# A change to a kernel

A Trainium2 kernel in Tile. Each change is traced through the code before it is run; then its result is given, and at the end why.

## The inputs

From the reference program:

~~~python
D_MODEL = 1024
BATCH = 1
SEQ = 1024
DEPTH = 2
GRID_W = 64
CTX_LEN = 256
HEAD_DIM = 64
ATTN_HEADS = 8
ATTN_KV_HEADS = 2
ATTN_GROUP = ATTN_HEADS // ATTN_KV_HEADS
ATTN_WIDTH = ATTN_HEADS * HEAD_DIM
KV_WIDTH = ATTN_KV_HEADS * HEAD_DIM
ATTN_SCALE = HEAD_DIM ** -0.5
Q_BLOCK = 128
ROPE_THETA = 10000.0
HYENA_WIDTH = 256
HYENA_ORDER = 2
SHORT_CONV = 3
FILTER_BANDS = 16
FILTER_EMB = 1 + 2 * FILTER_BANDS
FILTER_HIDDEN = 64
HYENA_TARGET = 1e-2
HYENA_FAST_DECAY_PCT = 0.3
HYENA_SLOW_DECAY_PCT = 1.5
HYENA_MIN_DECAY = math.log(HYENA_TARGET) / HYENA_SLOW_DECAY_PCT
HYENA_MAX_DECAY = math.log(HYENA_TARGET) / HYENA_FAST_DECAY_PCT
GLA_HEADS = 4
GLA_DK = 32
GLA_DV = 64
GLA_K_WIDTH = GLA_HEADS * GLA_DK
GLA_V_WIDTH = GLA_HEADS * GLA_DV
GLA_GATE_RANK = 16
GLA_GATE_TAU = 16.0
GLA_CHUNK = 64
MIX_WIDTH = ATTN_WIDTH + HYENA_WIDTH + GLA_V_WIDTH
FFN_HIDDEN = -(-8 * D_MODEL // (3 * 256)) * 256
N_MOD = 6
NORM_EPS = 1e-6
IN_WIDTH = sum(IN_SPLITS)
~~~

The reference program's inputs, by name, type and shape:

~~~text
x: float32 [1, 1024, 1024]
c: float32 [1, 1024]
ctx: float32 [1, 256, 1024]
c_ctx: float32 [1024]
ada_w: float32 [2, 1024, 6144]
ada_b: float32 [2, 6144]
norm1_g: float32 [2, 1024]
w_in: float32 [2, 1024, 2336]
q_norm_g: float32 [2, 64]
k_norm_g: float32 [2, 64]
hy_conv_w: float32 [2, 3, 768]
hy_conv_b: float32 [2, 768]
filt_w1: float32 [2, 33, 64]
filt_b1: float32 [2, 64]
filt_w2: float32 [2, 64, 64]
filt_b2: float32 [2, 64]
filt_w3: float32 [2, 64, 1024]
filt_freq: float32 [2, 64]
hy_bias: float32 [2, 2, 256]
gla_gate_w: float32 [2, 2, 16, 128]
gla_gate_b: float32 [2, 2, 128]
out_norm_g: float32 [2, 1024]
w_out: float32 [2, 1024, 1024]
norm2_g: float32 [2, 1024]
ffn_w1: float32 [2, 1024, 2816]
ffn_w3: float32 [2, 1024, 2816]
ffn_w2: float32 [2, 2816, 1024]
final_norm_g: float32 [1024]
~~~

## The kernel

This version passes the check below. Parts that the changes do not touch are left out, as marked.

~~~python
import math
from contextlib import ExitStack
import numpy as np
import concourse.bass as bass
import concourse.tile as tile
from concourse import mybir
F32 = mybir.dt.float32
F32R = mybir.dt.float32r
BF16 = mybir.dt.bfloat16
U32 = mybir.dt.uint32
AF = mybir.ActivationFunctionType
ALU = mybir.AluOpType
AX = mybir.AxisListType
P = 128
D = 1024
KC = D // P
NLAT, NCTX = 1024, 256
NTOK = NLAT + NCTX
BLK = [(0, 512), (512, 512), (1024, 256)]
DEPTH = 2
HID = 2816
NHC = HID // P
EPS = 1e-6
TWO_PI = 2.0 * math.pi
MAGIC = 1.5 * 2.0 ** 23
C_Q, C_K, C_V, C_HY, C_GQ, C_GK, C_GV, C_GR, C_GF = 0, 512, 640, 768, 1536, 1664, 1792, 2048, 2304
R_ADAB, R_N1, R_N2, R_CW, R_CB, R_HB, R_GB, R_ON, R_END = 0, 48, 56, 64, 82, 88, 92, 94, 102
def _round12(a):
    b = np.asarray(a, np.float32).view(np.uint32).astype(np.uint64)
    b = (b + 0x7FF + ((b >> 12) & 1)) & ~np.uint64(0xFFF)
    return b.astype(np.uint32).view(np.float32)
def _hilo(m):
    m = np.asarray(m, np.float64)
    hi = _round12(m.astype(np.float32))
    lo = _round12((m - hi).astype(np.float32))
    return hi, lo
def _pk(m):
    t, k = m.shape
    return np.stack([x.reshape(t // P, P, k).transpose(1, 0, 2).reshape(P, -1) for x in _hilo(m)])
# ... lines 40 to 59 left out
    def half(L):
        k, s = np.arange(L // 2), np.arange(L // 2)
        return np.cos(np.pi * (2 * k[None] + 1) * (2 * s[:, None] + 1) / (2 * L))
# ... lines 63 to 69 left out
    for L in (1024, 512, 256):
# ... lines 71 to 92 left out
OFF = {}
_o = 0
for _n, _w in (("n1024", 2048), ("n512", 512), ("n256", 128), ("cc", 128), ("cs", 128), ("icc", 128), ("ics", 128)):
    OFF[_n] = _o
    _o += _w
DFT_W = _o
class Builder:
    def __init__(self, tc, A, out, dbg=None):
        self.tc, self.nc, self.A, self.out = tc, tc.nc, A, out
        self.dbg = dbg or {}
        self.uid = 0
        self.epoch = None
    def nm(self, s):
        self.uid += 1
        return f"{s}_{self.uid}"
    def dump(self, name, ap):
        if name in self.dbg:
            self.nc.sync.dma_start(out=self.dbg[name], in_=ap)
    def pool(self, name, bufs=1, **kw):
        return self.tc.tile_pool(name=self.nm(name), bufs=bufs, **kw)
    def t(self, pool, shape, dt, tag, bufs=None):
        kw = {} if bufs is None else {"bufs": bufs}
        return pool.tile(shape, dt, name=self.nm(tag), tag=tag, **kw)
    def ps(self, role=None):
        role = self.role if role is None else role
        if role is None:
            role = self.cyc[self.nps % len(self.cyc)]
            self.nps += 1
        banks = self.banks[role]
        self.turn[role] = (self.turn[role] + 1) % len(banks)
        return self.psum.tile([P, 512], F32, name=self.nm("ps"), tag=f"ps{banks[self.turn[role]]}", bufs=1)
    def roles(self, *banks):
        self.banks, self.turn = banks, [-1] * len(banks)
    def act_table(self, name):
        if self.epoch is not None:
            self.epoch.__exit__(None, None, None)
        ins = self.nc.scalar.preload_act_table_set(name)
        self.tc.keep_in_program_order(ins)
        self.epoch = self.tc.issue_after(getattr(ins, "ins", ins))
        self.epoch.__enter__()
    def mm(self, out, w, x, start, stop):
        self.nc.tensor.matmul(out, w, x, start=start, stop=stop)
    def mm3(self, out, w, x, start, stop):
        self.mm(out, w[0], x[0], start, False)
        self.mm(out, w[0], x[1], False, False)
        self.mm(out, w[1], x[0], False, stop)
    def tr(self, out, in_, n=P):
        self.nc.tensor.transpose(out, in_, self.ident[:n, :n])
    def lo(self, eng, out, x, hi):
        eng.tensor_tensor(out=out, in0=x, in1=hi.bitcast(F32), op=ALU.subtract)
# ... lines 143 to 155 left out
    def setup(self, es):
        nc, tc, A = self.nc, self.tc, self.A
        self.role, self.nps, self.cyc = None, 0, (0, 1, 2, 3)
        self.roles((0, 1), (2, 3), (4, 5), (6, 7))
        self.psum = es.enter_context(tc.tile_pool(name="psum", bufs=8, space=bass.MemoryType.PSUM))
        self.const = es.enter_context(tc.tile_pool(name="const", bufs=1, side="right"))
        self.dram = es.enter_context(tc.tile_pool(name="dram", bufs=1, space=bass.MemoryType.DRAM))
        cp = self.const
        k = self.t(cp, [P, 2 * P + 19], F32, "shapes")
        nc.sync.dma_start(out=k, in_=A["c_k"])
        self.ident, self.blk, self.rot = k[:, 0:P], k[:, P:2 * P], k[:, 2 * P:]
        self.silc = self.t(cp, [P, KC, 2], F32, "silc")
        self.sel = self.t(cp, [P, 2, 2], F32, "sel")
        nc.gpsimd.memset(self.sel, 0.0)
        for w in range(2):
            nc.gpsimd.memset(self.sel[:, w, w:w + 1], 1.0)
        self.ones = self.t(cp, [P, P], F32, "ones")
        nc.gpsimd.memset(self.ones, 1.0)
        self.onesd = self.t(cp, [P, P], F32, "onesd")
        nc.gpsimd.memset(self.onesd, 1.0 / D)
        self.epsb = self.t(cp, [P, 1], F32, "epsb")
        nc.gpsimd.memset(self.epsb, EPS)
        self.vecs = self.t(cp, [P, 2, R_END], F32, "vecs")
        self.fvec = self.t(cp, [P, 3], F32, "fvec")
        self.fng = self.t(cp, [P, 8], F32, "fng")
        self.vec = [self.vecs[:, l] for l in range(DEPTH)]
        self.mod = [self.t(cp, [P, 48, 2], F32, f"mod{l}") for l in range(DEPTH)]
        d = self.dram
        self.hy_d = self.t(d, [6, P, NTOK], F32, "hy_d")
# ... lines 185 to 196 left out
    def vectors(self, vp):
        nc, A = self.nc, self.A
        for srcs in ((("c", None, 8), ("c_ctx", None, 8), ("filt_b1", None, 1), ("filt_b2", None, 1), ("filt_freq", None, 1),
# ... lines 200 to 211 left out
            ps = self.ps()[:, :r]
            self.tr(ps, raw[:r], r)
            if "c" in at:
                nc.scalar.activation(self.silc.rearrange("p k w -> p w k"), ps[:, 0:16].rearrange("p (w k) -> p w k", w=2), AF.Silu)
                nc.vector.tensor_copy(self.fvec, ps[:, 16:19])
                nc.vector.tensor_scalar_mul(self.fng, ps[:, at["final_norm_g"]:at["final_norm_g"] + 8], -0.5)
            for n, dst, cnt in srcs:
                if dst is not None:
                    o = ps[:, at[n]:at[n] + 2 * cnt].rearrange("p (l c) -> p l c", l=2)
                    nc.vector.tensor_scalar_mul(self.vecs[:, :, dst:dst + cnt], o, -0.5 if n == "out_norm_g" else 1.0)
    def ada_mod(self, l, part, c0, rows, ps):
        nc = self.nc
        m0, n = c0 // P, rows.shape[1] // P
        for m in range(n):
            self.tr(ps[:, 2 * m:2 * m + 2], rows[:, m * P:(m + 1) * P], 2)
        r = R_ADAB + part * 8 + m0
        b = self.vec[l][:, r:r + n].unsqueeze(2).to_broadcast([P, n, 2])
        nc.vector.tensor_tensor(out=self.mod[l][:, part * 8 + m0:part * 8 + m0 + n, :],
                                in0=ps[:, :2 * n].rearrange("p (a b) -> p a b", b=2), in1=b, op=ALU.add)
    def ada_pe(self, l, part, wp):
        nc = self.nc
        ps = [self.ps(), self.ps()]
        for k in range(KC):
            raw = self.t(wp, [P, D], F32, "ada", 3)
            nc.sync.dma_start(out=raw, in_=self.A["ada_w"][l, k * P:(k + 1) * P, part * D:(part + 1) * D])
            for i in range(2):
                self.mm(ps[i][:2], self.silc[:, k, :], raw[:, i * 512:(i + 1) * 512], k == 0, k == KC - 1)
        for i in range(2):
            rows = self.t(wp, [2, 512], F32, "adar", 1)
            nc.scalar.copy(rows, ps[i][:2])
            self.ada_mod(l, part, i * 512, rows, ps[i])
    def ada_dve(self, l, part, half, wp, accs=1):
        nc = self.nc
        acc = self.t(wp, [P, 2, 512], F32, "adaacc", accs)
        c0 = half * 512
        for k in range(KC):
            raw = self.t(wp, [P, 512], F32, "adv", 2)
            nc.sync.dma_start(out=raw, in_=self.A["ada_w"][l, k * P:(k + 1) * P, part * D + c0:part * D + c0 + 512])
            for w in range(2):
                s = self.silc[:, k, w:w + 1]
                if k == 0:
                    nc.vector.tensor_scalar(out=acc[:, w], in0=raw, scalar1=s, scalar2=None, op0=ALU.mult)
                else:
                    nc.vector.scalar_tensor_tensor(out=acc[:, w], in0=raw, scalar=s, in1=acc[:, w], op0=ALU.mult, op1=ALU.add)
        def finish():
            ps = self.ps()
            for w in range(2):
                self.mm(ps[:2], self.sel[:, w], acc[:, w], w == 0, w == 1)
            rows = self.t(wp, [2, 512], F32, "adar", 1)
            nc.scalar.copy(rows, ps[:2])
            self.ada_mod(l, part, c0, rows, ps)
        return finish
    def norm_scale(self, l, which):
        nc = self.nc
        sc = self.mod[l][:, (1 if which == 1 else 4) * 8:(1 if which == 1 else 4) * 8 + 8, :]
        g = self.vec[l][:, (R_N1 if which == 1 else R_N2):(R_N1 if which == 1 else R_N2) + 8]
        a = self.t(self.const, [P, 8, 2], F32, f"nsc{l}{which}")
        nc.vector.tensor_scalar(out=a, in0=sc, scalar1=-0.5, scalar2=-0.5, op0=ALU.mult, op1=ALU.add)
        nc.vector.tensor_tensor(out=a, in0=a, in1=g.unsqueeze(2).to_broadcast([P, 8, 2]), op=ALU.mult)
        return a
    def inv_rms(self, h, n, tp):
        nc = self.nc
        acc = self.t(tp, [P, 512], F32, "nacc", 1)[:, :n]
# ... lines 275 to 281 left out
        ps = self.ps()[:, :n]
        self.mm(ps, self.onesd, acc, True, True)
        return self.rsqrt(tp, ps, n, "nr", EPS)
    def norm_u(self, h, u, n, scale, shift, tp):
        nc = self.nc
        r = self.inv_rms(h, n, tp)
        for k in range(KC):
            x = self.t(tp, [P, 512], F32, "nx", 2)[:, :n]
            nc.vector.scalar_tensor_tensor(out=x, in0=h[:, k, :], scalar=scale[:, k:k + 1], in1=r, op0=ALU.mult, op1=ALU.mult)
            nc.scalar.activation(u[:, 0, k, :], x, AF.Identity, bias=shift[:, k:k + 1])
            nc.vector.scalar_tensor_tensor(out=u[:, 1, k, :], in0=x, scalar=shift[:, k:k + 1], in1=u[:, 0, k, :].bitcast(F32),
                                           op0=ALU.add, op1=ALU.subtract)
    def load_w(self, wp, src, n, lo_eng=None, bufs=None, raws=None):
        nc = self.nc
        raw = self.t(wp, [P, KC, P], F32, "raw", raws)
        nc.sync.dma_start(out=raw[:, :, :n], in_=src.rearrange("(k p) c -> p k c", p=P))
        hl = self.t(wp, [P, 2, KC, P], F32R, "hl", bufs)
        self.split(raw[:, :, :n], hl[:, 0, :, :n], hl[:, 1, :, :n], lo_eng)
        return hl
    def split(self, raw, hi, lo, lo_eng=None):
        self.nc.scalar.copy(hi, raw)
        self.lo(lo_eng or self.nc.gpsimd, lo, raw, hi)
    def load_h(self, hp, xp):
        nc, A = self.nc, self.A
        self.h = [self.t(hp, [P, KC, n], F32, f"h{b}") for b, (o, n) in enumerate(BLK)]
        def load(tci):
            src = A["x"][0, tci * P:(tci + 1) * P] if tci < 8 else A["ctx"][0, (tci - 8) * P:(tci - 7) * P]
            x = self.t(xp, [P, D], F32, "x", 3)
            nc.sync.dma_start(out=x, in_=src)
            return x
# ... lines 312 to 338 left out
        nc, A = self.nc, self.A
# ... lines 340 to 359 left out
    def load_dft(self, hp):
        dft = self.t(hp, [P, 2, DFT_W], F32R, "dft", 1)
        for s in range(2):
            self.nc.gpsimd.dma_start(out=dft[:, s], in_=self.A["c_dft"][s])
        return dft
    def filter_body(self, l, kinds, fp, dft):
        nc, A = self.nc, self.A
        def pg():
            return self.t(fp, [P, 1024], F32, "pg", 4)
        X = self.t(fp, [P, NTOK], F32R, "X", 1)
        for kind in kinds:
# ... lines 371 to 375 left out
            self.lo(nc.vector, X[64:P, t0:t0 + n], raw[64:P, :n], X[64:P, t0:t0 + n])
        def times(job):
            order, hf, kind, W1, W2 = job
            n, t0 = (NLAT, 0) if kind == "l" else (NCTX, NLAT)
# ... lines 380 to 411 left out
            return out + [(0, f)]
        def spectra(job, levels):
            order, hf, kind = job[:3]
            dst, q = (self.sp_d[l] if kind == "l" else self.spc_d)[order, hf], 0
# ... lines 416 to 444 left out
        for order in range(2):
# ... lines 446 to 462 left out
    def start(self, hp, sp, tp):
        x = self.load_h(hp, sp)
        next(x)
        mlp = self.filter_mlp(sp, tp)
        next(mlp)
        self.vectors(sp)
        for _ in mlp:
            pass
        self.act_table("natural_log_exp_and_others")
        for _ in x:
            pass
        self.ada_pe(0, 1, sp)
        for i in range(2):
            self.ada_dve(0, 0, i, sp)()
    def phase1(self, l):
        nc, A = self.nc, self.A
        last = l == DEPTH - 1
        W = A["w_in"][l]
        with ExitStack() as es:
            u = []
            up = es.enter_context(self.pool("u", reuse_waits="tile"))
            wc = self.pool("w1a", 2, side="right" if l == 0 else "left", reuse_waits="tile")
            wp = wc.__enter__()
            if l == 0:
                hp = self.hpool.__enter__()
            with ExitStack() as st:
                tp = st.enter_context(self.pool("n1", reuse_waits="tile"))
                if l == 0:
                    self.start(hp, st.enter_context(self.pool("start")), tp)
# ... lines 492 to 501 left out
            self.hpool.__exit__(None, None, None)
            fc = self.pool("filt", reuse_waits="tile")
            fp = fc.__enter__()
            self.cyc = (0, 1)
# ... lines 506 to 508 left out
            self.cyc = (2, 3)
            tpc = self.pool("t1", 2, side="right", reuse_waits="tile")
            tp = tpc.__enter__()
            def fm(wp, c0, blocks, evict, n=P, raws=None):
                hl = self.load_w(wp, W[:, c0:c0 + n], n, raws=raws)
                for b in blocks:
                    ps = self.ps()[:n, :BLK[b][1]]
                    for k in range(KC):
                        self.mm3(ps, (hl[:, 0, k, :n], hl[:, 1, k, :n]), (u[b][:, 0, k, :], u[b][:, 1, k, :]), k == 0, k == KC - 1)
                    evict(b, ps)
# ... lines 519 to 526 left out
                def ev(b, ps, x=x):
                    nc.scalar.copy(x[:, pos[b]:pos[b] + BLK[b][1]], ps)
# ... lines 529 to 543 left out
                def evr(b, ps, g=g, e=e):
                    o, n = BLK[b]
                    gb = g[:, o:o + n]
                    self.log_sigmoid(e[:, o:o + n], gb, ps)
                    nc.scalar.activation(gb, gb, AF.Exp)
                    nc.vector.tensor_tensor(out=gb, in0=ps, in1=gb, op=ALU.mult)
# ... lines 550 to 553 left out
                def evqk(b, ps, x=x, scale=scale):
                    o, n = BLK[b]
                    nc.scalar.activation(x[:, o:o + n], ps, AF.Copy, scale=scale)
# ... lines 557 to 563 left out
            if last:
                wc.__exit__(None, None, None)
            self.kvp = self.pool("kvp", 1, side="right", reuse_waits="tile")
            kvp = self.kvp.__enter__()
            self.V = [self.t(kvp, [P, 10, 64], F32, f"V{j}") for j in range(2)]
            self.gsc = self.t(kvp, [P, 2, 3, 10], F32, "gsc")
            wp = es.enter_context(self.pool("w1", 2, reuse_waits="tile"))
            with self.pool("t1g", 2, reuse_waits="tile") as tp:
                self.gla_prep(l, last, W, wp, tp, u)
            with self.pool("t1q", 2, reuse_waits="tile") as tp:
                self.qkv(l, last, W, wp, tp, u)
    def load_tm(self, wp, srcs):
# ... lines 576 to 587 left out
    def tm(self, u, hl, n, tci):
        b, o = min(tci // 4, 2), (tci % 4) * P
        ps = self.ps()[:, :n]
        for k in range(KC):
            x = (u[b][:, 0, k, o:o + P], u[b][:, 1, k, o:o + P])
            self.mm(ps, x[0], hl[:, 0, k, :n], k == 0, False)
            self.mm(ps, x[0], hl[:, 1, k, :n], False, False)
            self.mm(ps, x[1], hl[:, 0, k, :n], False, k == KC - 1)
        return ps
    def log_sigmoid(self, e, out, ps, m=None, b=None):
        nc = self.nc
        nc.scalar.activation(e, ps, AF.Abs, bias=0.0 if b is None else b)
        nc.scalar.activation(e, e, AF.Exp, scale=-1.0)
        nc.scalar.activation(e, e, AF.Ln, bias=1.0)
        if b is None:
            nc.vector.scalar_tensor_tensor(out=out, in0=ps, scalar=0.0, in1=e, op0=ALU.min, op1=ALU.subtract)
        else:
            nc.vector.tensor_scalar(out=m, in0=ps, scalar1=b, scalar2=0.0, op0=ALU.add, op1=ALU.min)
            nc.vector.tensor_tensor(out=out, in0=m, in1=e, op=ALU.subtract)
    def gla_prep(self, l, last, W, wp, tp, u):
        nc, A = self.nc, self.A
# ... lines 609 to 638 left out
        for d in range(2):
# ... lines 640 to 645 left out
            G = self.t(tp, [P, NTOK], F32, "t5", 3)
# ... lines 647 to 663 left out
            E = self.t(tp, [P, NTOK], F32, "t5", 3)
# ... lines 665 to 669 left out
            nc.sync.dma_start(out=self.gk_d[d], in_=G)
    def qkv(self, l, last, W, wp, tp, u):
        nc, A = self.nc, self.A
        rope = self.t(tp, [P, 8, 2, 64], F32, "rope", 1)
# ... lines 674 to 686 left out
        def heads(ps, nh, which, tci, out, scale):
# ... lines 688 to 708 left out
            nc.vector.tensor_tensor(out=out, in0=x, in1=y, op=ALU.add)
        def feature_major(xs, dst, c0):
            n = len(xs) * P
            ps = self.ps()[:, :n]
            for j, x in enumerate(xs):
                self.tr(ps[:, j * P:(j + 1) * P], x)
            f = self.t(tp, [P, 512], F32, "hf")[:, :n]
            nc.scalar.copy(f, ps)
            nc.sync.dma_start(out=dst[:, c0 * P:c0 * P + n], in_=f)
# ... lines 718 to 728 left out
        for half in range(2):
            hl, n = self.load_tm(wp, [W[:, C_Q + half * 256:C_Q + half * 256 + 256]])
            for b, (o, n) in enumerate(BLK[:2] if last else BLK):
# ... lines 732 to 737 left out
                for pr in range(2):
                    feature_major([q[:, 2 * pr:2 * pr + 2].rearrange("p h f -> p (h f)") for q in qs], self.qT_d[2 * half + pr], o // P)
    def headnorm(self, tp, o, chunk, b0, n, l, v=None, gate=None):
        nc = self.nc
        if v is None:
            sq = self.t(tp, [P, 512], F32, "hn")[:, :n]
            nc.scalar.activation(sq, o, AF.Square)
            v = self.ps()[:, :n]
            self.mm(v, self.blk, sq, True, True)
            r = self.rsqrt(tp, v, n, "hr", EPS)
        else:
            r = self.rsqrt(tp, v, n, "hr")
        y = self.t(tp, [P, 512], F32, "hyo")[:, :n]
        nc.vector.scalar_tensor_tensor(out=y, in0=o, scalar=self.vec[l][:, R_ON + chunk:R_ON + chunk + 1], in1=r, op0=ALU.mult, op1=ALU.mult)
        if gate is not None:
            nc.gpsimd.tensor_tensor(out=y, in0=y, in1=gate, op=ALU.mult)
        nc.sync.dma_start(out=self.y_d[chunk][:, b0:b0 + n], in_=y)
# ... lines 755 to 768 left out
    def attn_q(self, ap, h, ops, b):
# ... lines 770 to 773 left out
        raw = self.t(ap, [P, 512], F32, "qd", 3)[:, :n]
# ... lines 775 to 778 left out
        Z = self.zt[self.nz % 4]
# ... lines 780 to 783 left out
        kb = BLK if b < 2 else BLK[2:]
# ... lines 785 to 790 left out
        ps = self.ps(0)[:, :n]
# ... lines 792 to 795 left out
    def attn_o(self, ap, ops, b, Q):
# ... lines 797 to 799 left out
        X = self.ps(2)[:, :n]
        k0 = 0 if b < 2 else 8
        acc = [[None, None], [None, None]]
# ... lines 803 to 826 left out
    def attention(self, l, last, ap, np_):
        nc = self.nc
        self.zt = [self.t(ap, [P, 4, 65], F32, f"zt{i}", 1) for i in range(4)]
        self.nz = 0
        for z in self.zt:
            nc.gpsimd.memset(z, 0.0)
        blks = [0, 1] if last else [0, 1, 2]
        for kvh in range(2):
            ops = self.attn_kv(ap, kvh)
            for pr in range(2):
                for b in blks:
                    n = BLK[b][1]
                    h0 = kvh * 4 + pr * 2
                    Q = [self.attn_q(ap, h0 + j, ops, b) for j in range(2)]
                    X, acc = self.attn_o(ap, ops, b, Q)
                    ps = self.ps(2)[:, :n]
                    parts = [[a for a in acc[j] if a is not None] for j in range(2)]
                    for i in range(len(parts[0])):
                        for j in range(2):
                            self.mm(ps[64 * j:64 * j + 64], self.ones[:, :64], parts[j][i], i == 0, i == len(parts[0]) - 1)
                    ot = self.t(ap, [P, 512], F32, "ao", 2)[:, :n]
                    nc.vector.tensor_copy(ot, X)
                    sq, e = (self.t(ap, [P, 512], F32, "sq", 2)[:, :n] for _ in range(2))
                    nc.scalar.activation(sq, ot, AF.Square)
                    nc.scalar.activation(e, ps, AF.Square, scale=math.sqrt(EPS))
                    v = self.ps(2)[:, :n]
                    self.mm(v, self.blk, sq, True, True)
                    nc.vector.tensor_tensor(out=e, in0=v, in1=e, op=ALU.add)
                    self.headnorm(np_, ot, h0 // 2, BLK[b][0], n, l, v=e)
    def hyena(self, l, last, hp, np_, dft):
        nc = self.nc
        self.nmy = 5
        jobs = [("l", NLAT, 0)] + ([] if last else [("c", NCTX, NLAT)])
        for kind, n, t0 in jobs:
            for hf in range(2):
                z = self.t(hp, [P, 1024], F32, "pg", 5)[:, :n]
                nc.sync.dma_start(out=z, in_=self.hy_d[hf][:, t0:t0 + n])
                for order in range(2):
                    self.hyena_conv(l, kind, n, t0, order, hf, z, dft, hp)
                    yield
                for o in range(0, n, 512):
                    m = min(512, n - o)
                    self.headnorm(np_, z[:, o:o + m], 4 + hf, t0 + o, m, l)
    def halves(self, s, L, tile):
        nc = self.nc
        d, c = tile(L), tile(L)
        nc.gpsimd.tensor_tensor(out=c, in0=s[:, 0:L], in1=s[:, L:2 * L], op=ALU.add)
        nc.vector.tensor_tensor(out=d, in0=s[:, 0:L], in1=s[:, L:2 * L], op=ALU.subtract)
        return d, c
    def fold(self, f, d, L, cyc):
        nc = self.nc
        h = L // 2
        a, b = d[:, 0:h], d[:, h:L]
        if cyc:
            nc.vector.tensor_tensor(out=f[:, 0:h], in0=a, in1=b[:, ::-1], op=ALU.add)
            nc.vector.tensor_tensor(out=f[:, h:L], in0=a, in1=b[:, ::-1], op=ALU.subtract)
        else:
            nc.vector.tensor_tensor(out=f[:, 0:h], in0=a, in1=b[:, ::-1], op=ALU.subtract)
            nc.vector.tensor_tensor(out=f[:, h:L], in0=a[:, ::-1], in1=b, op=ALU.add)
    def mat(self, dft, nm, i, c0, w, cols):
        o = OFF[nm] + i * w + c0
        return dft[:, 0, o:o + cols], dft[:, 1, o:o + cols]
    def groups(self, levels):
        return [[x] for x in levels[:-2]] + [levels[-2:]]
    def transform(self, group, dft, hp):
        nc = self.nc
        chunks = [(L, j, f) for L, f in group for j in range(max(L, 256) // 256)]
        x = {}
        for c in range(0, len(chunks), 2):
            ps = self.ps()
            for i, (L, j, f) in enumerate(chunks[c:c + 2]):
                h = (L or 256) // 2
                self.tr(ps[:, i * 256:i * 256 + P], f[:, j * P:(j + 1) * P])
                self.tr(ps[:, i * 256 + P:i * 256 + 256], f[:, h + j * P:h + (j + 1) * P])
            m = self.t(hp, [P, 2, 512], F32R, "my", self.nmy)
            nc.scalar.copy(m[:, 0], ps)
            self.lo(nc.vector, m[:, 1], ps, m[:, 0])
            for i, (L, j, f) in enumerate(chunks[c:c + 2]):
                x[L, j] = m[:, :, i * 256:(i + 1) * 256]
        for c in range(0, len(chunks), 2):
            ps = self.ps()
            for i, (L, k, f) in enumerate(chunks[c:c + 2]):
                o = ps[:, i * 256:(i + 1) * 256]
                if L:
                    nk = L // 256
                    for j in range(nk):
                        self.mm3(o, self.mat(dft, f"n{L}", j, k * P, L // 2, P), (x[L, j][:, 0], x[L, j][:, 1]), j == 0, j == nk - 1)
                else:
                    for half, nm in ((0, "cc"), (1, "cs")):
                        sl = slice(half * P, half * P + P)
                        self.mm3(o[:, sl], self.mat(dft, nm, 0, 0, P, P), (x[L, 0][:, 0, sl], x[L, 0][:, 1, sl]), True, True)
            yield [(L, k) for L, k, f in chunks[c:c + 2]], ps
    def hyena_conv(self, l, kind, n, t0, order, hf, z, dft, hp):
        nc = self.nc
        spec = (self.sp_d[l] if kind == "l" else self.spc_d)[order, hf]
        def sig(L):
            return self.t(hp, [P, L], F32, "pg" if L == 1024 else f"sg{L}", {1024: 5, 512: 5, 256: 8}[L])
        s, levels = z, []
        for L in (1024, 512, 256):
            if L <= n:
                d = s
                if L < n:
                    d, s = self.halves(s, L, sig)
                f = sig(L)
                self.fold(f, d, L, False)
                levels.append((L, f))
        f = sig(256)
        self.fold(f, s, 256, True)
        levels.append((0, f))
        q, outs = 0, []
        for group in self.groups(levels):
            low = len(group) == 2
            L0 = group[0][0]
            nq = 6 if low else L0 // P
            sp = self.t(hp, [P, 8, P], F32, "spec", 3)
            nc.sync.dma_start(out=sp[:, :nq], in_=spec[:, q:q + nq])
            q += nq
            ys = {}
            for pair, ps in self.transform(group, dft, hp):
                pv = ps.rearrange("p (i a c) -> p i a c", i=2, a=2)
                t1 = self.t(hp, [P, 2, 2, P], F32, "t1", 2)
                t2 = self.t(hp, [P, 2, 2, P], F32, "t2", 2)
                if low:
                    h1 = sp[:, 0:4].rearrange("p (i a) c -> p i a c", i=2)
                    h2 = sp[:, 4:6].unsqueeze(2).to_broadcast([P, 2, 2, P])
                else:
                    k = pair[0][1]
                    h = sp[:, 2 * k:2 * k + 4].rearrange("p (i a) c -> p i a c", i=2)
                    h1, h2 = (h[:, :, a:a + 1].to_broadcast([P, 2, 2, P]) for a in range(2))
                nc.vector.tensor_tensor(out=t1, in0=pv, in1=h1, op=ALU.mult)
                nc.vector.tensor_tensor(out=t2, in0=pv[:, :, ::-1], in1=h2, op=ALU.mult)
                nc.gpsimd.tensor_tensor(out=t1[:, :, 0], in0=t1[:, :, 0], in1=t2[:, :, 0], op=ALU.subtract)
                nc.gpsimd.tensor_tensor(out=t1[:, :, 1], in0=t1[:, :, 1], in1=t2[:, :, 1], op=ALU.add)
                y = self.t(hp, [P, 2, 512], F32R, "my", self.nmy)
                t1 = t1.rearrange("p i a c -> p (i a c)")
                nc.scalar.copy(y[:, 0], t1)
                self.lo(nc.gpsimd, y[:, 1], t1, y[:, 0])
                for i, lk in enumerate(pair):
                    ys[lk] = y[:, :, i * 256:(i + 1) * 256]
            if L0 == 1024:
                pc, psn = [self.ps()], [self.ps()]
            else:
                ps = self.ps()
                w = L0 // 2
                pc = [ps[:, 2 * i * w:(2 * i + 1) * w] for i in range(len(group))]
                psn = [ps[:, (2 * i + 1) * w:(2 * i + 2) * w] for i in range(len(group))]
            for i, (L, f) in enumerate(group):
                h = (L or 256) // 2
                nk = h // P
                for half, out in ((0, pc[i]), (1, psn[i])):
                    for k in range(nk):
                        c = self.mat(dft, f"n{L}" if L else ("icc", "ics")[half], k, 0, h, h)
                        y = ys[L, k][:, :, half * P:half * P + P]
                        self.mm(out, y[:, 0], c[0], k == 0, False)
                        self.mm(out, y[:, 0], c[1], False, False)
                        self.mm(out, y[:, 1], c[0], False, k == nk - 1)
            b = self.t(hp, [P, 512], F32, "sg512", 5)
            for i, (L, f) in enumerate(group):
                h = (L or 256) // 2
                o, bi = sig(2 * h), b[:, i * h:(i + 1) * h]
                nc.scalar.copy(bi, psn[i])
                if L:
                    nc.vector.tensor_tensor(out=o[:, 0:h], in0=pc[i], in1=bi[:, ::-1], op=ALU.add)
                    nc.vector.tensor_tensor(out=o[:, h:L], in0=bi, in1=pc[i][:, ::-1], op=ALU.subtract)
                else:
                    nc.vector.tensor_tensor(out=o[:, 0:h], in0=pc[i], in1=bi, op=ALU.add)
                    nc.vector.tensor_tensor(out=o[:, h:2 * h][:, ::-1], in0=pc[i], in1=bi, op=ALU.subtract)
                outs.append((L, o))
        xg = self.t(hp, [P, 1024], F32, "pg", 5)[:, :n]
        nc.sync.dma_start(out=xg, in_=self.hy_d[2 + 2 * order + hf][:, t0:t0 + n])
        c = outs.pop()[1]
        while len(outs) > 1:
            L, o = outs.pop()
            e = sig(2 * L)
            nc.gpsimd.tensor_tensor(out=e[:, L:2 * L], in0=c, in1=o, op=ALU.subtract)
            nc.vector.tensor_tensor(out=e[:, 0:L], in0=c, in1=o, op=ALU.add)
            c = e
        L, o = outs.pop()
        hb = self.vec[l][:, R_HB + order * 2 + hf:R_HB + order * 2 + hf + 1]
        nc.vector.tensor_tensor(out=o[:, :n], in0=o[:, :n], in1=c[:, :n], op=ALU.add)
        nc.vector.scalar_tensor_tensor(out=z, in0=z, scalar=hb, in1=o[:, :n], op0=ALU.mult, op1=ALU.add)
        nc.vector.tensor_tensor(out=z, in0=z, in1=xg, op=ALU.mult)
    def gla(self, l, last, gp, np_):
        nc, A = self.nc, self.A
        mask = self.t(gp, [P, 2, P], U32, "mask", 1)
        nc.sync.dma_start(out=mask.bitcast(F32), in_=A["c_mask"].rearrange("p (d t) -> p d t", d=2))
        hb = self.t(gp, [P, 256], F32, "hb", 1)
        nc.sync.dma_start(out=hb, in_=A["c_hb"])
        v = self.t(gp, [P, 10, 256], F32, "gv", 1)
# ... lines 1016 to 1023 left out
        for d in range(2):
            order = [8, 9] + list(range(8)) if d == 0 else [9, 8] + list(range(7, -1, -1))
            S = None
            for i, c in enumerate(order):
# ... lines 1028 to 1039 left out
                if S is None:
                    S = kv
                else:
# ... lines 1043 to 1045 left out
                    S = S2
# ... lines 1047 to 1055 left out
        for c in (list(range(8)) if last else list(range(10))):
# ... lines 1057 to 1082 left out
            if j == 3 or c == 9:
# ... lines 1084 to 1088 left out
                ot = self.t(gp, [P, 2, 512], F32, "ot", 1)
                yield
    def phase2(self, l):
        last = l == DEPTH - 1
        with ExitStack() as es:
            ap = es.enter_context(self.pool("attn", side="right", reuse_waits="tile"))
            npa = es.enter_context(self.pool("hna", 2, side="right", reuse_waits="tile"))
            np_ = es.enter_context(self.pool("hn", 1, reuse_waits="tile"))
            awp = None if l else es.enter_context(self.pool("adaw", 1, reuse_waits="tile"))
            self.role = 3
            with self.pool("dft", 1, reuse_waits="tile") as dp, self.pool("hy", 1, reuse_waits="tile") as hp:
                dft = self.load_dft(dp)
                for _ in self.hyena(l, last, hp, np_, dft):
                    pass
            with self.pool("gla", 1, reuse_waits="tile") as gp:
                for _ in self.gla(l, last, gp, np_):
                    pass
            self.role = None
            self.attention(l, last, ap, npa)
            fins = [] if l else [self.ada_dve(0, 2, i, awp, 2) for i in range(2)]
            self.role = 3
            for f in fins:
                f()
            self.role = None
        self.kvp.__exit__(None, None, None)
    def phase34(self, l):
        nc, A = self.nc, self.A
        last = l == DEPTH - 1
        blks = [0, 1] if last else [0, 1, 2]
        self.hpool = self.pool("h", 1, side="right", reuse_waits="tile")
        hp = self.hpool.__enter__()
        self.h = [self.t(hp, [P, KC, n], F32, f"h{b}") for b, (o, n) in enumerate(BLK)]
        with ExitStack() as es:
            u = {}
            def norm(b, up, tp):
                w = 0 if b < 2 else 1
                u[b] = self.t(up, [P, 2, KC, BLK[b][1]], F32R, f"u{b}")
                self.norm_u(self.h[b], u[b], BLK[b][1], a[:, :, w], self.mod[l][:, 24:32, w], tp)
            up0 = es.enter_context(self.pool("u20", reuse_waits="tile"))
            with ExitStack() as e3:
                yp = e3.enter_context(self.pool("y", 2, reuse_waits="tile"))
                wo = e3.enter_context(self.pool("wo", 8, reuse_waits="tile"))
                wp = e3.enter_context(self.pool("w3", 1, reuse_waits="tile"))
                awp = None if l else e3.enter_context(self.pool("adaw", 1, reuse_waits="tile"))
                tp = e3.enter_context(self.pool("n2", reuse_waits="tile"))
                ws = []
                for m in range(8):
# ... lines 1136 to 1168 left out
                if fin:
                    fin()
            up = es.enter_context(self.pool("u2", reuse_waits="tile"))
            wp = es.enter_context(self.pool("w4", 2, reuse_waits="tile"))
            weights = {}
            def load(m):
                if m >= NHC:
                    return
                c = slice(m * P, (m + 1) * P)
                w1 = self.load_w(wp, A["ffn_w1"][l][:, c], P, bufs=3)
                w3 = self.load_w(wp, A["ffn_w3"][l][:, c], P, bufs=3)
                weights[m] = w1, w3
            load(0)
            with self.pool("n2", reuse_waits="tile") as tp:
                for b in blks[1:]:
                    norm(b, up, tp)
            self.act_table("silu_and_others")
            gp = es.enter_context(self.pool("g", 2, reuse_waits="tile"))
            nt = NLAT if last else NTOK
            ada = [] if last else [(p, i) for p in range(6) for i in range(2)]
            awp = None if last else es.enter_context(self.pool("adaw", 1, reuse_waits="tile"))
            fin = None
            for m0 in range(0, NHC, 2):
# ... lines 1192 to 1231 left out
    def finish(self):
        nc = self.nc
        with self.pool("fin", 2) as tp:
            for b in range(2):
                o, n = BLK[b]
                r = self.inv_rms(self.h[b], n, tp)
                for k in range(KC):
                    h = self.h[b][:, k, :]
                    nc.vector.scalar_tensor_tensor(out=h, in0=h, scalar=self.fng[:, k:k + 1], in1=r, op0=ALU.mult, op1=ALU.mult)
                for j in range(n // P):
                    ot = self.t(tp, [P, D], F32, "ot")
                    for g in range(2):
                        ps = self.ps()
                        for k in range(4):
                            self.tr(ps[:, k * P:(k + 1) * P], self.h[b][:, 4 * g + k, j * P:(j + 1) * P])
                        nc.scalar.copy(ot[:, g * 512:(g + 1) * 512], ps)
                    nc.sync.dma_start(out=self.out[0, o + j * P:o + (j + 1) * P], in_=ot)
        self.hpool.__exit__(None, None, None)
    def build(self):
        with ExitStack() as es:
            self.act_table("silu_and_others")
            self.setup(es)
            self.hpool = self.pool("h", 1, side="right")
            for l in range(DEPTH):
                self.phase1(l)
                self.phase2(l)
                self.phase34(l)
            self.act_table("natural_log_exp_and_others")
            self.finish()
            self.epoch.__exit__(None, None, None)
_INS = ["x", "c", "ctx", "c_ctx", "ada_w", "ada_b", "norm1_g", "w_in", "q_norm_g", "k_norm_g", "hy_conv_w", "hy_conv_b",
        "filt_w1", "filt_b1", "filt_w2", "filt_b2", "filt_w3", "filt_freq", "hy_bias", "gla_gate_w", "gla_gate_b",
        "out_norm_g", "w_out", "norm2_g", "ffn_w1", "ffn_w3", "ffn_w2", "final_norm_g"]
def kernel(**inputs):
# ... lines 1266 to 1268 left out
    arrays, A = {}, {}
    data = {n: np.ascontiguousarray(inputs[n]) for n in _INS}
    data.update({n: np.ascontiguousarray(a) for n, a in _consts().items()})
    for n, a in data.items():
        arrays[f"in_{n}"] = a
        A[n] = nc.dram_tensor(f"in_{n}", a.shape, mybir.dt.from_np(a.dtype), kind="ExternalInput").ap()
    out = nc.dram_tensor("out_0", (1, NLAT, D), F32, kind="ExternalOutput").ap()
# ... lines 1276 to 1280 left out
~~~

## The check

Each version is built for the chip and then run in the instruction-level simulator with its race detector on. The run must end, and the outputs must be finite and agree with the reference within bounds. A version can fail by a data race, a semaphore race, a deadlock, NaN or inf, wrong values, a read of memory that it has not written, or a refusal by the build. The simulator fills memory that was never written with NaN and refuses most reads of bytes that still belong to an earlier tile. Tile gives a tile its slot at its first write; tiles of one tag take their slots in the order in which the code first writes them, while other ready work may be reordered; a deadlock over slots is found when the kernel is built.

## Change 1, to the kernel above

~~~diff
--- before.py
+++ after.py
@@ -96,6 +96,7 @@
     OFF[_n] = _o
     _o += _w
 DFT_W = _o
+HYB = {1024: 6, 512: 5, 256: 10, "my": 6, "spec": 3, "t": 2}
 class Builder:
     def __init__(self, tc, A, out, dbg=None):
         self.tc, self.nc, self.A, self.out = tc, tc.nc, A, out
@@ -165,10 +166,6 @@
         nc.sync.dma_start(out=k, in_=A["c_k"])
         self.ident, self.blk, self.rot = k[:, 0:P], k[:, P:2 * P], k[:, 2 * P:]
         self.silc = self.t(cp, [P, KC, 2], F32, "silc")
-        self.sel = self.t(cp, [P, 2, 2], F32, "sel")
-        nc.gpsimd.memset(self.sel, 0.0)
-        for w in range(2):
-            nc.gpsimd.memset(self.sel[:, w, w:w + 1], 1.0)
         self.ones = self.t(cp, [P, P], F32, "ones")
         nc.gpsimd.memset(self.ones, 1.0)
         self.onesd = self.t(cp, [P, P], F32, "onesd")
@@ -219,27 +216,31 @@
                 if dst is not None:
                     o = ps[:, at[n]:at[n] + 2 * cnt].rearrange("p (l c) -> p l c", l=2)
                     nc.vector.tensor_scalar_mul(self.vecs[:, :, dst:dst + cnt], o, -0.5 if n == "out_norm_g" else 1.0)
-    def ada_mod(self, l, part, c0, rows, ps):
-        nc = self.nc
-        m0, n = c0 // P, rows.shape[1] // P
-        for m in range(n):
-            self.tr(ps[:, 2 * m:2 * m + 2], rows[:, m * P:(m + 1) * P], 2)
-        r = R_ADAB + part * 8 + m0
-        b = self.vec[l][:, r:r + n].unsqueeze(2).to_broadcast([P, n, 2])
-        nc.vector.tensor_tensor(out=self.mod[l][:, part * 8 + m0:part * 8 + m0 + n, :],
-                                in0=ps[:, :2 * n].rearrange("p (a b) -> p a b", b=2), in1=b, op=ALU.add)
-    def ada_pe(self, l, part, wp):
+    def ada_bias(self, l, part, c0, n):
+        r = R_ADAB + part * 8 + c0 // P
+        m = part * 8 + c0 // P
+        return self.mod[l][:, m:m + n, :], self.vec[l][:, r:r + n].unsqueeze(2).to_broadcast([P, n, 2])
+    def ada_pe(self, l, part, wp, silb):
         nc = self.nc
         ps = [self.ps(), self.ps()]
-        for k in range(KC):
-            raw = self.t(wp, [P, D], F32, "ada", 3)
-            nc.sync.dma_start(out=raw, in_=self.A["ada_w"][l, k * P:(k + 1) * P, part * D:(part + 1) * D])
+        for k in range(0, KC, 2):
+            raw = [self.t(wp, [P, D], F32, "ada", 6) for _ in range(2)]
+            for j in range(2):
+                nc.sync.dma_start(out=raw[j], in_=self.A["ada_w"][l, (k + j) * P:(k + j + 1) * P, part * D:(part + 1) * D])
             for i in range(2):
-                self.mm(ps[i][:2], self.silc[:, k, :], raw[:, i * 512:(i + 1) * 512], k == 0, k == KC - 1)
+                for j in range(2):
+                    self.mm(ps[i][64 * j:64 * j + 64], silb[:, k + j], raw[j][:, i * 512:(i + 1) * 512], k == 0, k == KC - 2)
         for i in range(2):
-            rows = self.t(wp, [2, 512], F32, "adar", 1)
-            nc.scalar.copy(rows, ps[i][:2])
-            self.ada_mod(l, part, i * 512, rows, ps[i])
+            rows = self.t(wp, [P, 512], F32, "adar", 1)
+            nc.scalar.copy(rows, ps[i])
+            pt = self.ps()
+            for m in range(4):
+                self.tr(pt[:, m * P:(m + 1) * P], rows[:, m * P:(m + 1) * P])
+            out, bias = self.ada_bias(l, part, i * 512, 4)
+            sums = self.t(wp, [P, 4, 2], F32, "adas", 2)
+            nc.vector.tensor_reduce(out=sums, in_=pt.rearrange("p (m j w x) -> p m w x j", m=4, j=2, w=2)[:, :, :, 0, :],
+                                    op=ALU.add, axis=AX.X)
+            nc.vector.tensor_tensor(out=out, in0=sums, in1=bias, op=ALU.add)
     def ada_dve(self, l, part, half, wp, accs=1):
         nc = self.nc
         acc = self.t(wp, [P, 2, 512], F32, "adaacc", accs)
@@ -256,10 +257,14 @@
         def finish():
             ps = self.ps()
             for w in range(2):
-                self.mm(ps[:2], self.sel[:, w], acc[:, w], w == 0, w == 1)
-            rows = self.t(wp, [2, 512], F32, "adar", 1)
-            nc.scalar.copy(rows, ps[:2])
-            self.ada_mod(l, part, c0, rows, ps)
+                self.mm(ps[64 * w:64 * w + 64], self.ones[:, :64], acc[:, w], True, True)
+            rows = self.t(wp, [65, 512], F32, "adar", 1)
+            nc.scalar.copy(rows, ps[:65])
+            ps = self.ps()[:, :4 * 65].rearrange("p (m r) -> p m r", m=4)
+            for m in range(4):
+                self.tr(ps[:, m], rows[:, m * P:(m + 1) * P], 65)
+            out, bias = self.ada_bias(l, part, c0, 4)
+            nc.vector.tensor_tensor(out=out, in0=ps[:, :, 0:65:64], in1=bias, op=ALU.add)
         return finish
     def norm_scale(self, l, which):
         nc = self.nc
@@ -471,9 +476,12 @@
         self.act_table("natural_log_exp_and_others")
         for _ in x:
             pass
-        self.ada_pe(0, 1, sp)
-        for i in range(2):
-            self.ada_dve(0, 0, i, sp)()
+        silb = self.t(sp, [P, KC, 64], F32, "silb")
+        nc = self.nc
+        nc.vector.tensor_copy(silb.rearrange("p k (w x) -> p (k w) x", w=2),
+                              self.silc.rearrange("p k w -> p (k w)").unsqueeze(2).to_broadcast([P, 2 * KC, 32]))
+        for part in (1, 0, 2):
+            self.ada_pe(0, part, sp, silb)
     def phase1(self, l):
         nc, A = self.nc, self.A
         last = l == DEPTH - 1
@@ -855,18 +863,19 @@
                     self.headnorm(np_, ot, h0 // 2, BLK[b][0], n, l, v=e)
     def hyena(self, l, last, hp, np_, dft):
         nc = self.nc
-        self.nmy = 5
-        jobs = [("l", NLAT, 0)] + ([] if last else [("c", NCTX, NLAT)])
-        for kind, n, t0 in jobs:
-            for hf in range(2):
-                z = self.t(hp, [P, 1024], F32, "pg", 5)[:, :n]
-                nc.sync.dma_start(out=z, in_=self.hy_d[hf][:, t0:t0 + n])
-                for order in range(2):
-                    self.hyena_conv(l, kind, n, t0, order, hf, z, dft, hp)
-                    yield
-                for o in range(0, n, 512):
-                    m = min(512, n - o)
-                    self.headnorm(np_, z[:, o:o + m], 4 + hf, t0 + o, m, l)
+        self.nmy = self.hyb["my"]
+        def job(kind, n, t0, hf):
+            z = self.t(hp, [P, n], F32, f"sg{n}", self.hyb[n])
+            nc.sync.dma_start(out=z, in_=self.hy_d[hf][:, t0:t0 + n])
+            for order in range(2):
+                yield from self.hyena_conv(l, kind, n, t0, order, hf, z, dft, hp)
+            for o in range(0, n, 512):
+                m = min(512, n - o)
+                self.headnorm(np_, z[:, o:o + m], 4 + hf, t0 + o, m, l)
+        for kind, n, t0 in [("l", NLAT, 0)] + ([] if last else [("c", NCTX, NLAT)]):
+            jobs = [job(kind, n, t0, hf) for hf in range(2)]
+            while jobs:
+                jobs = [j for j in jobs if next(j, self) is not self]
     def halves(self, s, L, tile):
         nc = self.nc
         d, c = tile(L), tile(L)
@@ -920,7 +929,7 @@
         nc = self.nc
         spec = (self.sp_d[l] if kind == "l" else self.spc_d)[order, hf]
         def sig(L):
-            return self.t(hp, [P, L], F32, "pg" if L == 1024 else f"sg{L}", {1024: 5, 512: 5, 256: 8}[L])
+            return self.t(hp, [P, L], F32, f"sg{L}", self.hyb[L])
         s, levels = z, []
         for L in (1024, 512, 256):
             if L <= n:
@@ -933,19 +942,20 @@
         f = sig(256)
         self.fold(f, s, 256, True)
         levels.append((0, f))
+        yield
         q, outs = 0, []
         for group in self.groups(levels):
             low = len(group) == 2
             L0 = group[0][0]
             nq = 6 if low else L0 // P
-            sp = self.t(hp, [P, 8, P], F32, "spec", 3)
+            sp = self.t(hp, [P, 8, P], F32, "spec", self.hyb["spec"])
             nc.sync.dma_start(out=sp[:, :nq], in_=spec[:, q:q + nq])
             q += nq
             ys = {}
             for pair, ps in self.transform(group, dft, hp):
                 pv = ps.rearrange("p (i a c) -> p i a c", i=2, a=2)
-                t1 = self.t(hp, [P, 2, 2, P], F32, "t1", 2)
-                t2 = self.t(hp, [P, 2, 2, P], F32, "t2", 2)
+                t1 = self.t(hp, [P, 2, 2, P], F32, "t1", self.hyb["t"])
+                t2 = self.t(hp, [P, 2, 2, P], F32, "t2", self.hyb["t"])
                 if low:
                     h1 = sp[:, 0:4].rearrange("p (i a) c -> p i a c", i=2)
                     h2 = sp[:, 4:6].unsqueeze(2).to_broadcast([P, 2, 2, P])
@@ -963,6 +973,7 @@
                 self.lo(nc.gpsimd, y[:, 1], t1, y[:, 0])
                 for i, lk in enumerate(pair):
                     ys[lk] = y[:, :, i * 256:(i + 1) * 256]
+                yield
             if L0 == 1024:
                 pc, psn = [self.ps()], [self.ps()]
             else:
@@ -980,7 +991,7 @@
                         self.mm(out, y[:, 0], c[0], k == 0, False)
                         self.mm(out, y[:, 0], c[1], False, False)
                         self.mm(out, y[:, 1], c[0], False, k == nk - 1)
-            b = self.t(hp, [P, 512], F32, "sg512", 5)
+            b = sig(512)
             for i, (L, f) in enumerate(group):
                 h = (L or 256) // 2
                 o, bi = sig(2 * h), b[:, i * h:(i + 1) * h]
@@ -992,7 +1003,8 @@
                     nc.vector.tensor_tensor(out=o[:, 0:h], in0=pc[i], in1=bi, op=ALU.add)
                     nc.vector.tensor_tensor(out=o[:, h:2 * h][:, ::-1], in0=pc[i], in1=bi, op=ALU.subtract)
                 outs.append((L, o))
-        xg = self.t(hp, [P, 1024], F32, "pg", 5)[:, :n]
+            yield
+        xg = sig(n)
         nc.sync.dma_start(out=xg, in_=self.hy_d[2 + 2 * order + hf][:, t0:t0 + n])
         c = outs.pop()[1]
         while len(outs) > 1:
@@ -1006,6 +1018,7 @@
         nc.vector.tensor_tensor(out=o[:, :n], in0=o[:, :n], in1=c[:, :n], op=ALU.add)
         nc.vector.scalar_tensor_tensor(out=z, in0=z, scalar=hb, in1=o[:, :n], op0=ALU.mult, op1=ALU.add)
         nc.vector.tensor_tensor(out=z, in0=z, in1=xg, op=ALU.mult)
+        yield
     def gla(self, l, last, gp, np_):
         nc, A = self.nc, self.A
         mask = self.t(gp, [P, 2, P], U32, "mask", 1)
@@ -1094,21 +1107,16 @@
             ap = es.enter_context(self.pool("attn", side="right", reuse_waits="tile"))
             npa = es.enter_context(self.pool("hna", 2, side="right", reuse_waits="tile"))
             np_ = es.enter_context(self.pool("hn", 1, reuse_waits="tile"))
-            awp = None if l else es.enter_context(self.pool("adaw", 1, reuse_waits="tile"))
             self.role = 3
+            self.hyb = HYB
             with self.pool("dft", 1, reuse_waits="tile") as dp, self.pool("hy", 1, reuse_waits="tile") as hp:
                 dft = self.load_dft(dp)
-                for _ in self.hyena(l, last, hp, np_, dft):
-                    pass
+                self.hyena(l, last, hp, np_, dft)
             with self.pool("gla", 1, reuse_waits="tile") as gp:
                 for _ in self.gla(l, last, gp, np_):
                     pass
             self.role = None
             self.attention(l, last, ap, npa)
-            fins = [] if l else [self.ada_dve(0, 2, i, awp, 2) for i in range(2)]
-            self.role = 3
-            for f in fins:
-                f()
             self.role = None
         self.kvp.__exit__(None, None, None)
     def phase34(self, l):
~~~

### Trace

1. Inventory, in diff order.
- `HYB` adds buffer counts: sg1024 6, sg512 5, sg256 10, my 6, spec 3, t 2.
- `setup` loses `self.sel`.
- `ada_mod` goes and `ada_bias` returns a `mod` slice and a bias slice, both [P, n, 2].
- `ada_pe` uses tag "ada" with 6 slots, 64-row outputs, a further PSUM tile `pt` for each i, and tags "adar" and "adas".
- `finish` in `ada_dve` uses `self.ones`, "adar" of [65, 512] and a second PSUM tile.
- `start` adds `silb` and runs parts 1, 0, 2.
- `hyena` interleaves two jobs; `hyena_conv` becomes a generator; in these two tag "pg" becomes "sg1024", or "sg256" for the context's `z` and `xg`.
- `phase2` drops "adaw" and part 2's `ada_dve`.

2. `silb`. The view "p k (w x) -> p (k w) x" has 16 groups of 32, and the source is `silc` as [P, 16] broadcast to [P, 16, 32]. So `silb[:, k, 32w+x]` equals `silc[:, k, w]`. `silc` is written in `vectors`, which `start` calls earlier. All 64 columns are filled.

3. `ada_pe` loop. For k=0, j=0 and 1 write `ps[i][0:64]` from chunk 0 and `ps[i][64:128]` from chunk 1, with start true. For k=2 and k=4 both flags are false; k=6 stops, since KC-2 is 6. Could the second half's start clear the first half's bits? The Trainium skill's PSUM page gives the zero region as the bank times the quadrants written. Rows 0-63 are quadrants 0-1 and rows 64-127 are quadrants 2-3, so the two sums stay apart. Four even and four odd chunks are covered.

4. `ada_pe` end. `rows` copies all 128 rows, all written. Four full transposes put row r of block m at `pt[:, m*128 + r]`, with r = 64j+32w+x. The view "p m w x j" at x=0 leaves [P, 4, 2, 2], and the reduce over j gives `sums` [P, 4, 2], even plus odd sums. The output is `mod[:, part*8 + i*4 : +4, :]`, with bias at `R_ADAB + part*8 + 4i`, the indices of the removed code. VectorE reads PSUM in one input only. With `role` None and `cyc` of four roles, `ps` takes two roles and each `pt` another, so no open bank is asked for again.

5. "ada" slots: 2 tiles per trip, 4 trips, 6 slots. Each is released by its two matmuls, so trip 3 (k=6) waits on trip 0's matmuls, which come earlier. "adar" with one slot: the second copy waits for the first four transposes. No cycle.

6. `finish`. `self.ones[:, :64]` times `acc[:, w]` fills rows 64w to 64w+63 with the column sums, in separate quadrants. `rows` takes rows 0 to 64; row 0 is w=0 and row 64 is w=1. `tr(..., 65)` has in [65, 128], identity 65×65 and out [128, 65], at columns 65m. 4*65 is 260 words, inside one bank. `0:65:64` selects 0 and 64, giving [P, 4, 2], matching `out`. `ones` is memset in `setup`. The tile before `ps` is read by `rows` and then freed; a second bank of the same or next role is used. Callers in phase34 are partly left out (1136-1168, 1192-1231), so whether another PSUM tile is open there is not visible.

7. Who writes `mod[0]` part 2 now? `for part in (1, 0, 2)` does, in `start`, before any phase34 reader. Visible uses of `sel` and `ada_mod` are all replaced.

8. Generators. `hyena` has no `yield` of its own; only the nested `job` does, so the plain call in `phase2` runs it. `next(j, self) is not self` keeps a job that yields None and drops a finished one, after its `headnorm`. Both orders are driven by `yield from`.

9. sg1024, 6 slots, latent job. The first segments write zA, fA, zB, fB: 4. `fA` is last read by the transposes of A's group 1024, then oA and oB are written: live zA, zB, oA, oB. A's tail writes xgA and eA: 6, exactly full. A's last three operations release oA, xgA and eA before B writes xgB and eB. Order 1 of A begins after B's tail, so its `f` finds room.

10. sg512, 5 slots. A writes d, c, f; d and c end in that segment. B then reaches f512A plus d, c, f: 4. Group 1024 adds a transient b: 3. Later o512A, o512B and b or e make 3. sg256, 10 slots: at most 2 + 4 in the first segments; context has z, f, f0 twice (6), later z, o, o0 twice plus xg (7). Both fit.

11. "my", 6 slots, the tightest. Group 1024 of A writes m0, m1, y0 and yields with m0 and m1 still needed; B does the same: 6 live. A's y1 is the seventh. Does it wait on itself? A's second-pair matmuls are the last readers of m0 and m1, and they need no new "my" tile; y1 is computed from their result. So slots free first. B's y1 follows likewise. Group 512 and the low group need one m and one y per job.

12. spec: one per job live across a yield, 2 of 3. t1 and t2 end by the `lo` of `y`, before the yield. PSUM role 3 has banks 6 and 7: each transform `ps` is consumed before the yield, and `pc` and `psn` (both banks for L0=1024) are read by `b` and `o` before theirs. Nothing in PSUM stays open across a switch of jobs.

13. Space. "hy" grows by 4096 (sg1024) + 2048 (sg256) + 4096 (my) = 10240 bytes per partition. Layer 0 loses "adaw": 2*4096 + 2*2048 + 2048 = 14336. Layer 1 had no "adaw", but the same other pools fitted beside it in layer 0, so the larger "hy" fits both. The "start" pool gains 12288 for "ada", 2048 for `silb` and small "adas", and loses 8192 of "adaacc" and "adv": about 6 KiB more. Its total includes left-out tiles in `filter_mlp` and `vectors`, so it cannot be formed.

14. Forecast. No printed line yields a race, a slot cycle or a wrong index. The riskiest new access is A's y1 in a full "my" tag, closed by the second pair's matmuls being the last readers of m0 and m1 ahead of it. The residual risks are the unseen "start" total and the open PSUM tiles around `fin()`. The version is expected to pass.

Verdict before the run: it passes the check (chance of passing: 77 in 100).

### Result

The version passed the check.

## Why change 1 passed

A near version was refused by the build:

~~~text
ValueError: Not enough space for pool "hy_827" with 110 kb per partition, max_allocated=0 in MemoryType.SB. There was 93.28125 kb per partition left
  Pool allocated at kernel.py:1112
  line 1285, in kernel: Builder(tc, A, out).build()
  line 1259, in build: with ExitStack() as es:
~~~

From that version to this one:

~~~diff
--- before.py
+++ after.py
@@ -97,5 +97,5 @@
     _o += _w
 DFT_W = _o
-HYB = {1024: 7, 512: 7, 256: 12, "my": 8, "spec": 4, "t": 2}
+HYB = {1024: 6, 512: 5, 256: 10, "my": 6, "spec": 3, "t": 2}
 class Builder:
     def __init__(self, tc, A, out, dbg=None):
~~~

The deciding place is the "hy" pool. The new line `HYB = {1024: 6, 512: 5, 256: 10, "my": 6, "spec": 3, "t": 2}` must give the two interleaved jobs enough slots and still fit beside the other pools.

Per partition the tags take 24 + 10 + 10 + 24 + 12 + 8 = 88 KiB, the last term being "t1" and "t2" together. The near version's counts give 28 + 14 + 12 + 32 + 16 + 8 = 110 KiB, exactly the "110 kb per partition" of the message, against 93.28125 left. The present pool leaves 5.28 KiB there. The deciding space rule comes from the message.

The counts also hold for slots. "sg1024" peaks at z and o of both jobs plus `xg` and `e`: six. "my" holds m0, m1 and y0 of both jobs, six, when a seventh is wanted. The second pair's forward matmuls, the last readers of m0 and m1, need no new "my" tile, so slots free.

Removing "adaw" from `phase2` takes away 14 KiB that stood beside "hy" in layer 0; with it, 88 + 14 = 102 KiB would likely not fit (not run).

On a chip. No chip run of this version is shown, and a pass in the simulator leaves that open.

The trace in hindsight. The forecast was right. Steps 9 to 11 decided the slots and step 13 the space. Recounted: growth 10240 bytes, "adaw" 14336, "sg1024" peak 6, "my" peak 6, context "sg256" peak 7. Step 13 argued by differences and formed no total for "hy"; it is 88 KiB, below the old layer 0 sum of 78 + 14 = 92 KiB. The pass settles the doubt over the "start" total, which rested on left-out tiles, and the doubt of step 6 over open PSUM tiles around the left-out callers of `finish`, within what the check covers.

To carry over. When two generators of one kernel are interleaved over a shared pool, count each tag's live tiles at every yield and at every first write between the yields against its slots, then add all tags in bytes against what the pools open beside it leave.
